# A change to a kernel

A Trainium2 kernel in Tile. Each change is traced through the code before it is run; then its result is given, and at the end why.

## The inputs

From the reference program:

~~~python
D_MODEL = 1024
BATCH = 1
SEQ = 512
DEPTH = 1
GRID_W = 64
HEAD_DIM = 64
A_HEADS = D_MODEL // (2 * HEAD_DIM)
A_KV_HEADS = A_HEADS // 4
A_WINDOW = 128
A_BLOCK = 128
B_HEADS = D_MODEL // (2 * HEAD_DIM)
B_KH_MAX = 8
B_KW = 16
D_FF = 4 * D_MODEL
EPS = 1e-6
A_WIDTH = A_HEADS * HEAD_DIM
A_KV_WIDTH = A_KV_HEADS * HEAD_DIM
B_WIDTH = B_HEADS * HEAD_DIM
IN_WIDTH = A_WIDTH + 2 * A_KV_WIDTH + 3 * B_WIDTH + 2 * D_MODEL
DEPTH_2 = 2
N_HEADS = D_MODEL // 128
QK_NOPE_DIM = 64
QK_ROPE_DIM = 32
QK_HEAD_DIM = QK_NOPE_DIM + QK_ROPE_DIM
V_HEAD_DIM = 64
ATTN_WIDTH = N_HEADS * V_HEAD_DIM
Q_LORA_RANK = D_MODEL // 4
KV_LORA_RANK = D_MODEL // 4
ROPE_THETA = 10000.0
Q_BLOCK = 128
FOURIER_WIDTH = D_MODEL // 2
FOURIER_GROUP_DIM = 128
N_FOURIER_GROUPS = FOURIER_WIDTH // FOURIER_GROUP_DIM
N_BRANCHES = 2
NORM_EPS = 1e-6
IN_WIDTH_2 = (Q_LORA_RANK + KV_LORA_RANK + QK_ROPE_DIM + ATTN_WIDTH
            + 2 * FOURIER_WIDTH + N_BRANCHES * D_MODEL)
def setup_inputs(seed=0):
    out = dict(first_inputs(seed))
    for name, value in second_inputs(seed + 1).items():
        if name != "x":
            out[name + "_2"] = value
    return out
def setup_inputs(seed=0):
    import zlib
    import numpy as np
    out = dict(_drawn_inputs(seed))
    spreads = {}
    factors = {'norm_mix': 8.0,
     'b_gate': 8.0,
     'sink': 8.0,
     'rpb': 6.852,
     'norm_mlp': 3.139,
     'norm_final': 2.822,
     'norm_g_2': 4.31,
     'q_latent_g_2': 8.0,
     'kv_latent_g_2': 8.0,
     'w_uq_2': 3.374,
     'q_head_g_2': 8.0,
     'k_head_g_2': 8.0,
     'b_merge_2': 8.0}
    for name, (base, spread) in spreads.items():
        noise = np.random.default_rng([zlib.crc32(name.encode()), seed]).standard_normal(out[name].shape)
        drawn = base * np.exp(spread * noise) if base else spread * noise
        out[name] = __import__('jax').numpy.asarray(drawn.astype(out[name].dtype))
    for name, factor in factors.items():
        out[name] = (out[name] * factor).astype(out[name].dtype)
    return out
~~~

## The kernel

This version passes the check below. Parts that the changes do not touch are left out, as marked.

~~~python
from collections import deque
import numpy as np
import concourse.bass as bass
import concourse.tile as tile
from concourse import mybir
F32 = mybir.dt.float32
F32R = mybir.dt.float32r
I32 = mybir.dt.int32
AF = mybir.ActivationFunctionType
ALU = mybir.AluOpType
AX = mybir.AxisListType
S, D = 512, 1024
EPS = 1e-6
NEG = -1e30
NSLOT = 20
def _r(a, n):
    return np.arange(a, a + n)
def plan():
    u = []
    def add(key, name, layer, rows, cols):
        u.append((key, name, layer, rows, cols))
    def win1(key, cols):
        add(key, "w_in", 0, _r(0, 1024), cols)
    def heads_a(base, p):
        return np.concatenate([_r(base + 64 * p, 64), _r(base + 64 * (p + 4), 64)])
    win1("kA", _r(512, 128))
    win1("vA", _r(640, 128))
    for p in range(4):
        win1(f"qA{p}", heads_a(0, p))
# ... lines 30 to 37 stand in the diff
        add(f"pA{jj}", "w_proj_a", 0, rows_a, _r(256 * jj, 256))
    for jj in range(4):
        win1(f"gB{2 * jj}", _r(3328 + 256 * jj, 128))
        add(f"pB{jj}", "w_proj_b", 0, _r(0, 512), _r(256 * jj, 256))
        win1(f"gB{2 * jj + 1}", _r(3328 + 256 * jj + 128, 128))
    for j in range(8):
        add(f"wo{j}", "w_out", 0, _r(0, 1024), _r(128 * j, 128))
    for h in range(2):
        for f in range(16):
            add(f"up{h}_{f}", "w_up", 0, _r(0, 1024), _r(2048 * h + 128 * f, 128))
        for j in range(8):
            for e in range(2):
                add(f"dn{h}_{j}_{e}", "w_down", 0, _r(2048 * h + 1024 * e, 1024), _r(128 * j, 128))
    for l in range(2):
        L = f"L{l}"
        def win2(key, c0, n=128, r0=0, nr=1024):
            add(L + key, "w_in_2", l, _r(r0, nr), _r(c0, n))
# ... lines 55 to 61 left out
        kn = np.concatenate([_r(128 * h, 64) for h in range(8)])
        add(L + "kn", "w_ukv_2", l, _r(0, 256), kn)
        add(L + "q0", "w_uq_2", l, _r(0, 256), _r(0, 384))
        add(L + "vv", "w_ukv_2", l, _r(0, 256), kn + 64)
        add(L + "q1", "w_uq_2", l, _r(0, 256), _r(384, 384))
# ... lines 67 to 72 left out
        for g0, nm, w in ((2080, "a", "w_attn_proj_2"), (3104, "f", "w_fourier_proj_2")):
# ... lines 74 to 80 left out
def unit_cols(u):
    key, name, layer, rows, cols = u
# ... lines 83 to 97 left out
class Kern:
# ... lines 99 to 105 left out
        self.raw, self.hl = {}, {}
        self.n_dma = self.n_split = 0
        self.cur = -1
    def act(self, out, in_, func=AF.Copy, scale=1.0, bias=None, accum=None):
        kw = {}
        if bias is not None:
            kw["bias"] = bias
        if accum is not None:
            kw["accum_out"] = accum
        self.nc.scalar.activation(out=out, in_=in_, func=func, scale=scale, **kw)
    def tt(self, out, a, b, op, eng=None):
        (eng or self.nc.vector).tensor_tensor(out=out, in0=a, in1=b, op=op)
    def ts(self, out, a, s1, op0, s2=None, op1=None, eng=None):
        kw = {} if op1 is None else {"op1": op1}
        (eng or self.nc.vector).tensor_scalar(out=out, in0=a, scalar1=s1, scalar2=s2, op0=op0, **kw)
    def stt(self, out, a, s, b, op0, op1):
        self.nc.vector.scalar_tensor_tensor(out=out, in0=a, scalar=s, in1=b, op0=op0, op1=op1)
    def mm3(self, ps, w, x, start, stop, **kw):
        (wh, wl), (xh, xl) = w, x
        mm = self.nc.tensor.matmul
        mm(ps, lhsT=wh, rhs=xh, start=start, stop=False, **kw)
        mm(ps, lhsT=wh, rhs=xl, start=False, stop=False, **kw)
        mm(ps, lhsT=wl, rhs=xh, start=False, stop=stop, **kw)
    def split(self, hi, lo, src, scale=None, eng=None):
        if scale is None:
            self.act(hi, src)
            self.tt(lo, src, hi.bitcast(F32), ALU.subtract, eng)
        else:
            self.act(hi, src, scale=scale)
            self.stt(lo, src, scale, hi.bitcast(F32), ALU.mult, ALU.subtract)
    def attach(self, gen, main_ns, n_steps):
        self.finish_side()
        self.side, self.credit = gen, 0.0
        self.spacing = main_ns / max(n_steps, 1)
# ... lines 140 to 154 left out
            t = self.wraw.tile([128, 1024], F32, name="wraw", tag="wraw")
# ... lines 156 to 159 left out
    def emit_split(self, upto):
        while self.n_split < min(upto, len(self.units)):
# ... lines 162 to 165 left out
            raw = self.raw.pop(i)
# ... lines 167 to 181 left out
    def slot(self, base=False):
        s = next(x for x in self.free if not base or any(x is r for r in self.R))
        self.free = deque(x for x in self.free if x is not s)
        return s
    def give(self, *slots):
        self.free.extend(slots)
    def tmp(self):
        return self.tmps.tile([128, 512], F32, name="tmp", tag="tmp")
    def ps(self, tag):
        return self.psum[tag].tile([128, 512], F32, name="ps_" + tag, tag=tag)
    def gcol(self, name, i=0, n=1):
        c = GC[name][0] + i
        return self.gv[:, c:c + n]
# ... lines 195 to 204 left out
    def transposes(self, ps, srcs, m=128):
        for i, s in enumerate(srcs):
            self.nc.tensor.transpose(ps[0:m, 128 * i:128 * i + 128], s, self.ident)
# ... lines 208 to 212 left out
    def rsqrt(self, out, v, n):
        y, a = self.nw[:, 0, 0:n], self.nw[:, 1, 0:n]
        self.ts(y.bitcast(I32), v.bitcast(I32), -0.5, ALU.mult, 1597463007.0, ALU.add)
        for i in range(3):
            self.tt(a, y, y, ALU.mult)
            self.stt(a, a, -0.5, v, ALU.mult, ALU.mult)
            self.stt(out if i == 2 else y, a, 1.5, y, ALU.add, ALU.mult)
    def bcast(self, dst, r4):
        ps = self.ps("t")
        for t in range(4):
            self.nc.tensor.matmul(
                ps[:, 128 * t:128 * t + 128], lhsT=r4[:, t:t + 1].to_broadcast([128, 128]),
                rhs=self.ident, start=True, stop=True, skip_group_check=True)
        self.act(dst, ps)
    def small(self, name, n):
        return self.sm.tile([128, n], F32, name=name)
    def run(self):
        tc, nc = self.tc, self.nc
        from contextlib import ExitStack
        with ExitStack() as st:
            def pool(name, bufs, **kw):
                return st.enter_context(tc.tile_pool(name=name, bufs=bufs, **kw))
            cst = pool("cst", 1)
            self.sm = pool("sm", 1)
            self.raw_bufs = 2
            self.wraw = pool("wraw", self.raw_bufs)
# ... lines 239 to 241 left out
            self.psum = {
                "mm": pool("ps_mm", 3, space=P), "s": pool("ps_s", 2, space=P),
                "t": pool("ps_t", 2, space=P), "pv": pool("ps_pv", 1, space=P),
# ... lines 245 to 247 left out
            self.ident = cst.tile([128, 128], F32, name="ident")
            self.gv = cst.tile([128, NG], F32, name="gv")
            self.rope = cst.tile([128, 2, 4, 32], F32, name="rope")
            self.ones = cst.tile([128, 2], F32, name="ones")
            self.nw = cst.tile([128, 2, 32], F32, name="nw")
            self.cd = cst.tile([128, 2, 256], F32R, name="cd")
# ... lines 254 to 260 stand in the diff
            nc.vector.memset(self.ones, 1.0)
            with tc.tile_pool(name="p0", bufs=1) as p0:
                self.start(p0)
            with tc.tile_pool(name="p1", bufs=1) as p1:
                self.block1(p1)
            with tc.tile_pool(name="pm", bufs=1) as pm:
                extra = [pm.tile([128, 2, 512], F32R, name=f"M{i}") for i in range(6)]
                self.give(*extra)
                self.mlp()
                self.free = deque(x for x in self.free if all(x is not e for e in extra))
            with tc.tile_pool(name="p2", bufs=1) as p2:
                self.alloc2(p2)
                for l in range(2):
                    self.layer(l)
    def start(self, p0):
# ... lines 276 to 283 stand in the diff
            if t == 1:
                nc.sync.dma_start(out=self.gv, in_=self.d["gv"])
                self.emit_dma(1)
        self.emit_dma(2)
        self.xg = [self.slot() for _ in range(8)]
# ... lines 289 to 323 stand in the diff
                    x = self.xg[kk]
                    self.mm3(self.first[k][:, cols], (wt[:, 0, c:c + 128], wt[:, 1, c:c + 128]),
                             (x[:, 0, cols], x[:, 1, cols]), kk == 0, kk == 7, skip_group_check=True)
        self.cur = 2
        nc.sync.dma_start(out=self.rope, in_=self.d["rope"])
        for j in range(4, 8):
            nc.sync.dma_start(out=self.xsp[j], in_=self.A[j])
        self.ts(self.bgh, self.gv[:, GC["bg"][0]:GC["bg"][0] + 48], 0.5, ALU.mult)
    def block1(self, p1):
        nc = self.nc
        xg = self.xg
        self.PT = [p1.tile([128, 2, 1536], F32R, name=f"PT{i}") for i in range(2)]
        self.SP = [p1.tile([128, 1280], F32, name=f"SP{i}") for i in range(2)]
# ... lines 337 to 344 stand in the diff
            wt = self.w(key)
# ... lines 346 to 378 stand in the diff
            self.act(v[:, :, :, 0:64], src)
            self.tt(v[:, :, :, 64:128], src, v[:, :, :, 0:64].bitcast(F32), ALU.subtract)
            return s
# ... lines 382 to 388 stand in the diff
        def run_a():
            for p in range(4):
                yield from self.pair1(0, p, qA[p], kA, vA)
            self.give(kA, vA)
            for p in range(4):
                qB, kB, vB = kvB[p]
# ... lines 395 to 408 stand in the diff
        for jj in range(4):
            wt = self.w(f"pA{jj}")
            for e in range(2):
                ps = self.ps("mm")
                self.mtile2(ps, wt, e, qA)
                a = self.MA[2 * jj + e]
                self.stt(a, a, 1.0, ps, ALU.add, ALU.mult)
            self.w_after()
        self.give(*qA)
        yB = [q for q, _, _ in kvB]
# ... lines 419 to 425 stand in the diff
        self.give(*m)
    def load_bias(self, n):
        if n < 16:
            self.nc.sync.dma_start(out=self.BI[n % 2], in_=self.d["bias"][n])
# ... lines 430 to 439 stand in the diff
            g = self.n_head + h
            if i == 0:
# ... lines 442 to 452 stand in the diff
            nc.vector.tensor_tensor_reduce(
                out=o, in0=ps[:, 0:w], in1=bi[:, boff[i]:boff[i] + w], scale=1.0,
                scalar=sink if br == 0 else -3e38, op0=ALU.add, op1=ALU.max,
                accum_out=st[:, i:i + 1])
            self.ts(st[:, 4 + i:5 + i], st[:, i:i + 1], -1.0, ALU.mult)
            self.act(o, o, AF.Exp, bias=st[:, 4 + i:5 + i], accum=st[:, 8 + i:9 + i])
            l = st[:, 8 + i:9 + i]
            if br == 0:
                self.act(st[:, 12 + i:13 + i], st[:, 4 + i:5 + i], AF.Exp, bias=sink)
                self.tt(st[:, 16 + i:17 + i], l, st[:, 12 + i:13 + i], ALU.add)
                l = st[:, 16 + i:17 + i]
            nc.vector.reciprocal(out=st[:, 20 + i:21 + i], in_=l)
            self.ts(o, o, st[:, 20 + i:21 + i], ALU.mult)
        def T(n):
# ... lines 467 to 515 stand in the diff
        m = []
        for jj in range(4):
            pw = None
            for e in range(2):
                j = 2 * jj + e
                wt = self.w(f"{gk}{j}")
                ps = self.ps("mm")
                self.mtile(ps, wt, 0, xg, 8)
                th = self.tmp()
                if scaled:
                    self.tt(th, ps, self.rb, ALU.mult)
                    self.act(th, th, AF.Tanh, scale=0.5, bias=bias[:, b0 + j:b0 + j + 1])
                else:
                    self.act(th, ps, AF.Tanh, scale=0.5, bias=bias[:, b0 + j:b0 + j + 1])
                if e == 0:
                    self.w_after()
                    pw = self.w(f"{pk}{jj}")
                if callable(y):
                    y = y()
                ps = self.ps("mm")
                self.mtile2(ps, pw, e, y)
                if final:
                    t2 = self.tmp()
                    self.stt(t2, th, 1.0, ps, ALU.add, ALU.mult)
                    self.tt(t2, t2, self.MA[j], ALU.add, nc.gpsimd)
                    s = self.slot()
                    self.split(s[:, 0, :], s[:, 1, :], t2, eng=nc.gpsimd)
                    m.append(s)
                else:
                    self.stt(self.MA[j], th, 1.0, ps, ALU.add, ALU.mult)
                self.w_after()
        return m
# ... lines 548 to 566 left out
    def w_out(self, L, scale, m, gain, last, resident):
# ... lines 568 to 570 left out
        xg = []
        for j in range(8):
            wt = self.w(f"{L}wo{j}")
# ... lines 574 to 582 left out
        self.xg = xg
    def finals(self, j):
        nc = self.nc
        ps = self.ps("t")
# ... lines 587 to 595 left out
    def mlp(self):
        nc = self.nc
        xg = self.xg
        r2 = self.small("r2", 4)
        for h in range(2):
            us = []
            for f in range(16):
                wt = self.w(f"up{h}_{f}")
                ps = self.ps("mm")
                self.mtile(ps, wt, 0, xg, 8)
                if h == 0 and f == 0:
                    pss = self.ps("s")
# ... lines 608 to 627 left out
            for j in range(8):
                ps = self.ps("mm")
                for e in range(2):
                    wt = self.w(f"dn{h}_{j}_{e}")
# ... lines 632 to 646 left out
        self.xg = nxt
    def alloc2(self, p2):
# ... lines 649 to 658 left out
        raw = self.tmps.tile([128, 512], F32, name="tmp", tag="tmp")
# ... lines 660 to 666 left out
    def layer(self, l):
# ... lines 668 to 672 left out
        L = f"L{l}"
        xg = self.xg
        G1, G2 = ("mm", "mm", "mm", "pv"), ("s", "s", "t", "t")
        r1, a1 = self.small(f"r1_{l + 1}", 4), self.small(f"a1_{l}", 4)
# ... lines 677 to 688 left out
        def natural(keys, nks, ncol, xs, tags):
            pss = [self.ps(t) for t in tags]
            k0, tot = 0, sum(nks)
            for key, nk in zip(keys, nks):
                wt = self.w(L + key)
                for k in range(nk):
                    c = k * ncol
                    for t in range(4):
                        x = xs[k0 + k]
                        ts_ = slice(128 * t, 128 * t + 128)
# ... lines 699 to 714 left out
        pss = self.ps("mm")
# ... lines 716 to 744 left out
        def uf(i):
            wt = self.w(L + f"uf{i}")
# ... lines 747 to 757 left out
        for src, g in ((qnf, f"kl_{l}"), (knf, f"ql_{l}")):
# ... lines 759 to 775 left out
        def nat2(key, ncol, cs, tags):
            wt = self.w(L + key)
            pss = [self.ps(t) for t in tags]
            for t in range(4):
                ts_ = slice(128 * t, 128 * t + 128)
# ... lines 781 to 786 left out
        for t in range(4):
            src = pk[t].rearrange("p (h d) -> p h d", h=8)
# ... lines 789 to 791 left out
            nc.vector.tensor_reduce(out=v4(hk)[:, :, t], in_=sq.rearrange("p (h d) -> p h d", h=8),
                                    axis=AX.X, op=ALU.add)
        self.w_after()
        def q_half(e, tags):
            pq = nat2(f"q{e}", 384, cqT, tags)
            for t in range(4):
# ... lines 798 to 800 left out
                nc.vector.tensor_reduce(
                    out=v4(hq)[:, 4 * e:4 * e + 4, t], in_=sq[:, 0:384].rearrange("p (h d) -> p h d", h=4),
                    axis=AX.X, op=ALU.add)
# ... lines 804 to 827 left out
        pv = nat2("vv", 512, ckvT, G1)
        V, vslots = [], []
        for t in range(4):
            s = self.slot()
            v = s.rearrange("p a b -> p (a b)").rearrange("p (h d) -> p h d", h=8)
            src = pv[t].rearrange("p (h d) -> p h d", h=8)
# ... lines 834 to 842 left out
        self.ts(hq, hq, 96.0 ** -0.5, ALU.mult)
        self.give(*cT)
        save_x(4, 8)
        zA, zF = self.A[4:8], self.A[0:4]
        def silu(key, dst):
            wt = self.w(L + key)
            ps = self.ps("mm")
            self.mtile(ps, wt, 0, xg, 8)
            t, th = self.tmp(), self.tmp()
            self.tt(t, ps, self.rb, ALU.mult)
            self.act(th, t, AF.Tanh, scale=0.5)
            self.stt(dst, th, 1.0, t, ALU.add, ALU.mult)
            self.w_after()
        self.oz = []
        self.attach(self.heads2(l, V, v4(hq), zA, prep), 11 * 5200, 8 * 4 * 2 + 8 * 4 + 6)
        for i in range(4):
            silu(f"za{i}", zA[i])
# ... lines 860 to 862 left out
        for i in range(4):
            silu(f"zf{i}", zF[i])
        bias = self.bgh[:, 16 + 16 * l:32 + 16 * l]
        fz = []
        phase = []
        def o_z():
            self.finish_side()
            self.give(*vslots)
# ... lines 871 to 878 stand in the diff
        def f_z():
            self.finish_side()
            phase[0].__exit__(None, None, None)
            return fz
        m = self.gates(L + "gf", L + "pf", f_z, xg, bias, 8, True, True)
        self.give(*fz)
# ... lines 885 to 948 stand in the diff
        def qk(h, which):
            src = self.qn if which == "q" else self.kn
            ps = self.ps("t")
            self.transposes(ps, [src[:, t, h, :] for t in range(4)], 96)
            s = self.slot()
            self.split(s[0:96, 0, :], s[0:96, 1, :], ps[0:96, :], self.gcol(f"{which}h_{l}")[0:96, :])
            sl[which, h] = s
        def Smm(n):
# ... lines 957 to 960 left out
            c = slice(128 * i, 128 * i + 128)
            self.mm3(ps, (q[0:96, 0, c], q[0:96, 1, c]), (k[0:96, 0, :], k[0:96, 1, :]), True, True)
            P = self.P[n % 4]
            r = rq[:, h, i:i + 1]
            nc.vector.tensor_reduce(out=st[:, i, 0:1], in_=ps, axis=AX.X, op=ALU.max, negate=True)
            self.tt(st[:, i, 1:2], st[:, i, 0:1], r, ALU.mult)
            self.act(P, ps, AF.Exp, scale=r, bias=st[:, i, 1:2], accum=st[:, i, 2:3])
            nc.vector.reciprocal(out=st[:, i, 3:4], in_=st[:, i, 2:3])
            self.ts(P, P, st[:, i, 3:4], ALU.mult)
            if i == 3:
                self.give(sl.pop(("q", h)), sl.pop(("k", h)))
        PTs = {}
        def T(n):
            h, i = divmod(n, 4)
            if i % 2 == 0:
                PTs[n // 2] = (self.slot(), self.slot())
            pt = PTs[n // 2]
            ps = self.ps("t")
            P = self.P[n % 4]
            self.transposes(ps, [P[:, 128 * j:128 * j + 128] for j in range(4)])
            src = ps.rearrange("p (j q) -> p j q", j=4)
            d = [x.rearrange("p a b -> p (a b)").rearrange("p (j q) -> p j q", j=4)
                 [:, :, 128 * (i % 2):128 * (i % 2) + 128] for x in pt]
            self.split(d[0], d[1], src)
        pvs = {}
        o32 = {}
        def PV(n2):
            h, half = divmod(n2, 2)
            if half == 0:
                pvs[h] = self.ps("pv")
            ps = pvs[h]
            pt = PTs.pop(n2)
            for j in range(4):
                for e in range(2):
                    x = pt[e].rearrange("p a b -> p (a b)")
                    nc.tensor.matmul(
                        ps[:, 256 * half:256 * half + 256], lhsT=V[j][:, h, :],
                        rhs=x[:, 256 * j:256 * j + 256], start=(j == 0 and e == 0),
                        stop=(j == 3 and e == 1), skip_group_check=True)
            self.give(*pt)
            if half == 0:
                return
            s = h % 2
            if s == 0:
                o32[h // 2] = self.o32[(h // 2) % 2]
            o = o32[h // 2]
            a, b = slice(64 * s, 64 * s + 64), slice(64 - 64 * s, 128 - 64 * s)
            t = self.tmp()
            self.act(t[a, :], ps[b, :])
            self.tt(o[a, :], ps[a, :], t[a, :], ALU.add)
        self.o32 = self.sq
# ... lines 1012 to 1020 stand in the diff
        qk(0, "k")
        yield
        for n in range(32 + 4):
            if n < 32:
                h, i = divmod(n, 4)
# ... lines 1026 to 1028 left out
                yield
                if i == 1 and h < 7:
                    qk(h + 1, "q")
                    yield
                if i == 2 and h < 7:
                    qk(h + 1, "k")
                    yield
            if 2 <= n < 34:
                T(n - 2)
                yield
            if n >= 4 and n % 2 == 0:
                n2 = (n - 4) // 2
                PV(n2)
                yield
                if n2 % 4 == 3:
                    fin(n2 // 4)
# ... lines 1045 to 1057 stand in the diff
    half = 16
    inv = np.float32(10000.0) ** (-np.arange(half, dtype=np.float32) / np.float32(half))
    ang = (pos.astype(np.float32)[:, None] * inv[None, :]).astype(np.float32).astype(np.float64)
    cos, sin = np.cos(ang), np.sin(ang)
    ct = np.concatenate([cos, cos], axis=1)
    sn = np.concatenate([-sin, sin], axis=1)
    rope = np.stack([ct, sn], axis=0).reshape(2, 4, 128, 32).transpose(2, 0, 1, 3)
    out["rope"] = np.ascontiguousarray(rope.astype(np.float32))
    out["ident"] = np.eye(128, dtype=np.float32)
# ... lines 1067 to 1082 stand in the diff
        dr = rk[None, :] - rq[:, None] + 7
        dc = np.clip(ck[None, :] - cq[:, None] + 15, 0, 30)
        for h in range(8):
            b[8 + h, :, off:off + w] = np.where(ok, rpb[h][dr, dc], np.float32(NEG))
    out = b[[0, 4, 1, 5, 2, 6, 3, 7] + list(range(8, 16))]
    return np.ascontiguousarray(out)
def _gains(I):
    g = np.ones((128, NG), np.float32)
# ... lines 1091 to 1093 left out
    cols = lambda a: np.asarray(a).reshape(-1, 128).T
    put("g1", cols(I["norm_mix"][0]))
    put("gm", cols(I["norm_mlp"][0]))
    put("gf", cols(I["norm_final"]))
    put("bg", cols(I["b_gate"][0]))
    put("sink", np.broadcast_to(I["sink"][0], (128, 8)))
    for l in range(2):
        put(f"g2_{l}", cols(I["norm_g_2"][l]))
        put(f"ql_{l}", cols(I["q_latent_g_2"][l]))
        put(f"kl_{l}", cols(I["kv_latent_g_2"][l]))
        put(f"bm_{l}", cols(I["b_merge_2"][l].reshape(-1)))
        for nm, src in (("q", I["q_head_g_2"][l]), ("k", I["k_head_g_2"][l])):
            g[0:64, GC[f"{nm}h_{l}"][0]] = src[0:64]
            r = np.asarray(src)[64:96]
            put(f"{nm}r_{l}", np.broadcast_to(np.concatenate([r, r[16:32], r[0:16]]), (128, 64)))
    return g
def arrays(I):
    t = _tables()
    us = plan()
    wall = np.zeros((len(us), 128, 1024), np.float32)
    for i, u in enumerate(us):
        key, name, layer, rows, cols = u
        w = I[name][layer][rows][:, cols]
        nk, nc_ = len(rows) // 128, len(cols)
        wall[i, :, 0:nk * nc_] = w.reshape(nk, 128, nc_).transpose(1, 0, 2).reshape(128, nk * nc_)
# ... lines 1119 to 1125 stand in the diff
def kernel(**inputs):
    import concourse.bacc as bacc
    from concourse.bass_utils import run_bass_kernel_spmd
    arr = arrays({k: np.asarray(v) for k, v in inputs.items()})
    nc = bacc.Bacc("TRN2", target_bir_lowering=False, num_devices=1)
    ins = {k: nc.dram_tensor(f"in_{k}", a.shape, mybir.dt.from_np(a.dtype), kind="ExternalInput").ap()
           for k, a in arr.items()}
    out = nc.dram_tensor("out", [S, D], F32, kind="ExternalOutput").ap()
# ... lines 1134 to 1136 left out
    return r.results[0]["out"].reshape(1, S, D)
~~~

## The check

Each version is built for the chip and then run in the instruction-level simulator with its race detector on. The run must end, and the outputs must be finite and agree with the reference within bounds. A version can fail by a data race, a semaphore race, a deadlock, NaN or inf, wrong values, a read of memory that it has not written, or a refusal by the build. The simulator fills memory that was never written with NaN and refuses most reads of bytes that still belong to an earlier tile. Tile gives a tile its slot at its first write; tiles of one tag take their slots in the order in which the code first writes them, while other ready work may be reordered; a deadlock over slots is found when the kernel is built. The race detector takes semaphore waits and drains, with what follows from them, as order. Queue order serves between TensorE's matmuls and transposes, except in the row-tile case below; on another engine it does not order a compute instruction's write after an earlier compute instruction's read, whatever the distance. It also counts as data races, when nothing orders them, two engines on one PSUM bank and 32-partition quadrant, reads included; two matmuls from different row tiles of one tiling mode into one bank and quadrant; and two Pool instructions in which different Q7 cores both read or both write the same 16 partitions, the cores being counted from each operand's start partition. A wait on an engine's compute instruction covers its earlier compute instructions. Most reads of SBUF or PSUM bytes last written under another tensor's name are refused, padding included.

## Change 1, to the kernel above

~~~diff
--- before.py
+++ after.py
@@ -30,8 +30,8 @@
     for j in range(8):
         win1(f"gA{j}", _r(2304 + 128 * j, 128))
     for p in range(4):
+        win1(f"vB{p}", _r(1792 + 128 * p, 128))
         win1(f"kB{p}", _r(1280 + 128 * p, 128))
-        win1(f"vB{p}", _r(1792 + 128 * p, 128))
         win1(f"qB{p}", _r(768 + 128 * p, 128))
     rows_a = np.concatenate([heads_a(0, p) for p in range(4)])
     for jj in range(4):
@@ -254,7 +254,8 @@
             self.bgh = cst.tile([128, 48], F32, name="bgh")
             self.rb = cst.tile([128, 512], F32, name="rb")
             self.ssum = [cst.tile([128, 512], F32, name=f"ssum{i}") for i in range(2)]
-            self.A = [cst.tile([128, 512], F32, name=f"A{i}") for i in range(12)]
+            self.AA = cst.tile([128, 12, 512], F32, name="AA")
+            self.A = [self.AA[:, i, :] for i in range(12)]
             self.R = [cst.tile([128, 2, 512], F32R, name=f"R{i}") for i in range(NSLOT)]
             self.MA = self.A[4:12]
             self.free = deque(self.R)
@@ -276,8 +277,7 @@
         nc = self.nc
         xn = [p0.tile([128, 1024], F32, name=f"xn{t}") for t in range(4)]
         junk = p0.tile([128, 1024], F32, name="junk")
-        ssq, r1, mh = self.small("ssq0", 4), self.small("r1_0", 4), self.small("mh", 2)
-        nc.vector.memset(mh, -0.5)
+        ssq, r1 = self.small("ssq0", 4), self.small("r1_0", 4)
         nc.sync.dma_start(out=self.ident, in_=self.d["ident"])
         for t in range(4):
             nc.sync.dma_start(out=xn[t], in_=self.d["x"][128 * t:128 * t + 128, :])
@@ -289,35 +289,29 @@
         keys = ("kA", "vA", "qA0")
         self.first = {k: self.ps("mm") for k in keys}
         for hf in range(2):
-            c2, cols = slice(2 * hf, 2 * hf + 2), slice(256 * hf, 256 * hf + 256)
-            for t in (2 * hf, 2 * hf + 1):
-                self.act(junk, xn[t], AF.Square, accum=ssq[:, t:t + 1])
-            self.ts(r1[:, c2], ssq[:, c2], 1.0 / D, ALU.mult, EPS, ALU.add)
-            self.tt(r1[:, c2], r1[:, c2], mh, ALU.pow, nc.gpsimd)
+            cols = slice(256 * hf, 256 * hf + 256)
             pss = [self.ps(t) for t in ("s", "s", "t", "t")]
             for t in range(2):
                 for j in range(8):
                     c = 256 * (j % 2) + 128 * t
                     nc.tensor.transpose(pss[j // 2][:, c:c + 128], xn[2 * hf + t][:, 128 * j:128 * j + 128], self.ident)
-            pb = self.ps("pv")
-            for t in range(2):
-                nc.tensor.matmul(
-                    pb[:, 128 * t:128 * t + 128], lhsT=r1[:, 2 * hf + t:2 * hf + t + 1].to_broadcast([128, 128]),
-                    rhs=self.ident, start=True, stop=True, skip_group_check=True)
-            self.act(self.rb[:, cols], pb[:, 0:256])
             if hf == 0:
                 self.emit_split(1)
             for j in range(8):
                 ps = pss[j // 2][:, 256 * (j % 2):256 * (j % 2) + 256]
-                h = self.tmp()[:, 0:256]
                 s = self.xg[j]
-                self.stt(h, ps, self.gcol("g1", j), self.rb[:, cols], ALU.mult, ALU.mult)
-                self.split(s[:, 0, cols], s[:, 1, cols], h, eng=nc.gpsimd if j % 2 else None)
+                self.split(s[:, 0, cols], s[:, 1, cols], ps, self.gcol("g1", j))
                 if j % 2:
-                    for jj in (j - 1, j):
-                        self.act(self.A[jj][:, cols], pss[j // 2][:, 256 * (jj % 2):256 * (jj % 2) + 256])
+                    self.act(self.AA[:, j - 1:j + 1, cols], pss[j // 2].rearrange("p (j c) -> p j c", j=2))
             self.emit_split(3)
+            for t in (2 * hf, 2 * hf + 1):
+                self.act(junk, xn[t], AF.Square, accum=ssq[:, t:t + 1])
+            if hf == 1:
+                self.ts(r1, ssq, 1.0 / D, ALU.mult, EPS, ALU.add)
+                self.rsqrt(r1, r1, 4)
             for i, k in enumerate(keys):
+                if hf == 1 and i == 2:
+                    self.bcast(self.rb, r1)
                 wt = self.hl[i]
                 for kk in range(8):
                     c = 128 * kk
@@ -337,8 +331,8 @@
         self.BI = [p1.tile([128, 896], F32, name=f"BI{i}") for i in range(2)]
         self.st1 = [p1.tile([128, 24], F32, name=f"st1_{i}") for i in range(2)]
         self.n_head = 0
-        perm_src = lambda ps: ps.rearrange("p (r b c) -> p b r c", r=8, b=4)
-        perm_dst = lambda t: t.rearrange("p (b r c) -> p b r c", r=8, b=4)
+        by_col = lambda t: t.rearrange("p (r c) -> p c r", r=8)
+        flat_col = lambda t: t.rearrange("p (c r) -> p c r", r=8)
         def proj(key):
             if key in self.first:
                 return self.first.pop(key)
@@ -346,33 +340,33 @@
             ps = self.ps("mm")
             self.mtile(ps, wt, 0, xg, 8)
             return ps
+        def scaled(key, scale, perm):
+            ps = proj(key)
+            t = self.tmp()
+            if perm:
+                self.stt(flat_col(t), by_col(ps), scale, by_col(self.rb), ALU.mult, ALU.mult)
+            else:
+                self.stt(t, ps, scale, self.rb, ALU.mult, ALU.mult)
+            return t
         def qk(key, scale, perm):
-            ps = proj(key)
+            t = scaled(key, scale, perm)
             s = self.slot()
-            hi, lo, src = s[:, 0, :], s[:, 1, :], ps
-            if perm:
-                hi, lo, src = perm_dst(hi), perm_dst(lo), perm_src(ps)
-            self.act(hi, src, scale=scale)
-            if scale == 1.0:
-                self.tt(lo, src, hi.bitcast(F32), ALU.subtract)
-            elif perm:
-                t = self.tmp()
-                tv = perm_dst(t)
-                self.ts(tv, src, scale, ALU.mult)
-                self.tt(s[:, 1, :], t, s[:, 0, :].bitcast(F32), ALU.subtract, nc.gpsimd)
-            else:
-                self.stt(lo, src, scale, hi.bitcast(F32), ALU.mult, ALU.subtract)
+            self.split(s[:, 0, :], s[:, 1, :], t, eng=nc.gpsimd)
             self.w_after()
             return s
         def vstack(key, perm):
-            ps = proj(key)
-            t = self.tmp()
-            self.act(perm_dst(t) if perm else t, perm_src(ps) if perm else ps)
+            t = scaled(key, 1.0, perm)
             self.w_after()
             return t
-        def vstack2(t):
+        def vstack2(t, perm):
             pt = self.ps("t")
-            self.transposes(pt, [t[:, 128 * b:128 * b + 128] for b in range(4)])
+            if perm:
+                ends = self.tmp()[:, 0:128]
+                nc.vector.tensor_copy(out=ends.rearrange("p (a b) -> p a b", b=64),
+                                      in_=t.rearrange("p (a b) -> p a b", b=64)[:, 0:8:7, :])
+                self.transposes(pt, [ends] + [t[:, c:c + 128] for c in (64, 192, 320)])
+            else:
+                self.transposes(pt, [t[:, 128 * b:128 * b + 128] for b in range(4)])
             s = self.slot()
             v = s.rearrange("p a b -> p (a b)").rearrange("p (j h d) -> p j h d", j=4, h=2)
             src = pt.rearrange("p (j h d) -> p j h d", j=4, h=2)
@@ -382,7 +376,7 @@
         kA = qk("kA", 1.0, False)
         vt = vstack("vA", False)
         qA = [qk("qA0", 0.125, False)]
-        vA = vstack2(vt)
+        vA = vstack2(vt, False)
         self.load_bias(0)
         qA += [qk(f"qA{p}", 0.125, False) for p in range(1, 4)]
         kvB = []
@@ -395,14 +389,16 @@
                 yield from self.pair1(1, p, qB, kB, vB)
                 self.give(kB, vB)
         def qkv_b(p):
+            vt = vstack(f"vB{p}", True)
             kB = qk(f"kB{p}", 1.0, True)
-            vt = vstack(f"vB{p}", True)
             qB = qk(f"qB{p}", 0.125, True)
-            kvB.append((qB, kB, vstack2(vt)))
+            kvB.append((qB, kB, vstack2(vt, True)))
         self.attach(run_a(), 25 * 5200, 8 * 18)
         for j in range(8):
             ps = proj(f"gA{j}")
-            self.act(self.MA[j], ps, AF.Tanh, scale=0.5, bias=self.bgh[:, j:j + 1])
+            t = self.tmp()
+            self.tt(t, ps, self.rb, ALU.mult)
+            self.act(self.MA[j], t, AF.Tanh, scale=0.5, bias=self.bgh[:, j:j + 1])
             self.w_after()
         for p in range(4):
             qkv_b(p)
@@ -419,7 +415,7 @@
         def y_b():
             self.finish_side()
             return yB
-        m = self.gates("gB", "pB", y_b, xg, self.bgh, 8, None, True)
+        m = self.gates("gB", "pB", y_b, xg, self.bgh, 8, True, True)
         self.give(*yB)
         self.give(*xg)
         self.w_out("", 0.5, m, "gm", False, 4)
@@ -430,10 +426,12 @@
     def pair1(self, br, p, q, k, v):
         nc = self.nc
         y32 = self.tmp()
-        order = []
-        widths = (256, 384, 384, 256)
-        boff = (0, 256, 256, 640)
-        soff = (0, 256, 640, 1024)
+        if br == 0:
+            keys, widths = (0, 0, 128, 256), (256, 384, 384, 256)
+            boff, soff = (0, 256, 256, 640), (0, 256, 640, 1024)
+        else:
+            keys, widths = (0, 64, 192, 320), (192, 256, 256, 192)
+            boff = soff = (0, 192, 448, 704)
         vv = v.rearrange("p a b -> p (a b)").rearrange("p (j h d) -> p j h d", j=4, h=2)
         def S(n):
             h, i = divmod(n, 4)
@@ -442,11 +440,11 @@
                 self.load_bias(g + 1)
             rs = slice(64 * h, 64 * h + 64)
             st, sp, bi = self.st1[g % 2], self.SP[g % 2], self.BI[g % 2]
-            j0, w = max(i - 1, 0), widths[i]
+            k0, w = keys[i], widths[i]
             ps = self.ps("s")
             self.mm3(ps[:, 0:w],
                      (q[rs, 0, 128 * i:128 * i + 128], q[rs, 1, 128 * i:128 * i + 128]),
-                     (k[rs, 0, 128 * j0:128 * j0 + w], k[rs, 1, 128 * j0:128 * j0 + w]),
+                     (k[rs, 0, k0:k0 + w], k[rs, 1, k0:k0 + w]),
                      True, True)
             o = sp[:, soff[i]:soff[i] + w]
             sink = self.gcol("sink", p + 4 * h) if br == 0 else None
@@ -467,49 +465,61 @@
             h, i = divmod(n, 4)
             g = self.n_head + h
             sp, pt = self.SP[g % 2], self.PT[g % 2]
-            j0, w = max(i - 1, 0), widths[i]
-            nb = w // 128
+            w = widths[i]
             ps = self.ps("t")
-            self.transposes(ps, [sp[:, soff[i] + 128 * b:soff[i] + 128 * b + 128] for b in range(nb)])
-            s0 = (i + 1) * 128 + j0 * 256
-            src = ps[:, 0:w].rearrange("p (j q) -> p j q", j=nb)
-            dst = [pt[:, e, s0:s0 + 256 * nb].rearrange("p (j q) -> p j q", j=nb)[:, :, 0:128]
-                   for e in range(2)]
+            if br == 0:
+                nb, j0 = w // 128, max(i - 1, 0)
+                cs = [128 * b for b in range(nb)]
+                s0 = (i + 1) * 128 + j0 * 256
+            else:
+                nb, cs = 2, (0, w - 128)
+                s0 = 256 * i + 128
+            self.transposes(ps, [sp[:, soff[i] + c:soff[i] + c + 128] for c in cs])
+            src, dst = ps[:, 0:128 * nb], [pt[:, e, s0:s0 + 128 * nb] for e in range(2)]
+            if br == 0:
+                src = src.rearrange("p (j q) -> p j q", j=nb)
+                dst = [pt[:, e, s0:s0 + 256 * nb].rearrange("p (j q) -> p j q", j=nb)[:, :, 0:128]
+                       for e in range(2)]
             self.split(dst[0], dst[1], src)
         def PV(h):
             g = self.n_head + h
             pt = self.PT[g % 2]
             ps = self.ps("pv")
-            first = True
-            for j in range(4):
-                i0, i1 = max(j - 1, 0), min(j + 1, 3)
+            full = slice(0, 128)
+            if br == 0:
+                todo = []
+                for j in range(4):
+                    i0, i1 = max(j - 1, 0), min(j + 1, 3)
+                    todo.append((full, j, j * 384 + (i0 - j + 1) * 128, i0, i1 - i0 + 1))
+            else:
+                todo = [(slice(0, 64), 0, 128, 0, 1)]
+                todo += [(full, j, 256 * j, j - 1, 2) for j in (1, 2, 3)]
+                todo += [(slice(64, 128), 0, 1024, 3, 1)]
+            for n, (rows, j, c, i0, ni) in enumerate(todo):
                 for e in range(2):
-                    c = j * 384 + (i0 - j + 1) * 128
-                    w = (i1 - i0 + 1) * 128
                     nc.tensor.matmul(
-                        ps[:, 128 * i0:128 * i0 + w], lhsT=vv[:, j, h, :], rhs=pt[:, e, c:c + w],
-                        start=first, stop=(j == 3 and e == 1), skip_group_check=True)
-                    first = False
+                        ps[:, 128 * i0:128 * (i0 + ni)], lhsT=vv[rows, j, h, :], rhs=pt[rows, e, c:c + 128 * ni],
+                        start=(n == 0 and e == 0), stop=(n == len(todo) - 1 and e == 1), skip_group_check=True)
             a, b = slice(64 * h, 64 * h + 64), slice(64 - 64 * h, 128 - 64 * h)
             t = self.tmp()
             self.act(t[a, :], ps[b, :])
             o, x0, x1 = y32[a, :], ps[a, :], t[a, :]
             if br == 1:
-                o = o.rearrange("p (r b c) -> p b r c", r=8, b=4)
-                x0 = x0.rearrange("p (b r c) -> p b r c", r=8, b=4)
-                x1 = x1.rearrange("p (b r c) -> p b r c", r=8, b=4)
+                o = o.rearrange("p (r c) -> p c r", r=8)
+                x0 = x0.rearrange("p (c r) -> p c r", r=8)
+                x1 = x1.rearrange("p (c r) -> p c r", r=8)
             self.tt(o, x0, x1, ALU.add)
-        for n in range(8 + 3):
+        for n in range(8 + 4):
             if n < 8:
                 S(n)
                 yield
-            if 2 <= n < 10:
-                T(n - 2)
+            if 3 <= n < 11:
+                T(n - 3)
                 yield
-            if n in (6, 10):
-                PV(n // 6 - 1 if n == 6 else 1)
+            if n in (7, 11):
+                PV(n // 11)
                 yield
-        self.split(q[:, 0, :], q[:, 1, :], y32, eng=nc.gpsimd)
+        self.split(q[:, 0, :], q[:, 1, :], y32, eng=None if br == 1 and p == 3 else nc.gpsimd)
         self.n_head += 2
     def gates(self, gk, pk, y, xg, bias, b0, scaled, final, last_scale=None):
         nc = self.nc
@@ -871,8 +881,9 @@
             pa.__exit__(None, None, None)
             phase.append(tc.tile_pool(name=f"pf{l}", bufs=1))
             pool = phase[0].__enter__()
-            F = [pool.tile([128, 2, 1024], F32R, name=f"F{i}") for i in range(2)]
-            self.attach(self.fourier(F, r1, zF, fz), 6.8 * 7800, 13)
+            F = pool.tile([128, 2, 4, 256], F32R, name="F")
+            Y = [pool.tile([128, 2, 4, 128], F32, name=f"Y{i}") for i in range(4)]
+            self.attach(self.fourier(F, Y, r1, zF, fz), 6.8 * 7800, 13)
             return self.oz
         self.gates(L + "ga", L + "pa", o_z, xg, bias, 0, True, None)
         self.give(*self.oz)
@@ -885,64 +896,77 @@
         self.give(*xg)
         self.w_out(L, 0.25, m, "g2_1", l == 1, 0)
         self.give(*m)
-    def fourier(self, F, r1, zF, fz):
+    def fourier(self, F, Y, r1, zF, fz):
         nc = self.nc
         uT = []
         for g in range(4):
             s = self.slot()
             self.split(s[:, 0, :], s[:, 1, :], self.A[8 + g], eng=nc.gpsimd)
             uT.append(s)
-        for c in range(2):
-            raw = self.wraw.tile([128, 1024], F32, name="wraw", tag="wraw")
-            nc.sync.dma_start(out=raw, in_=self.d["dft_s"][c])
-            self.split(F[c][:, 0, :], F[c][:, 1, :], raw)
+        raw = self.wraw.tile([128, 1024], F32, name="wraw", tag="wraw")
+        nc.sync.dma_start(out=raw, in_=self.d["dft_s"])
+        flat = F.rearrange("p e r c -> p e (r c)")
+        self.split(flat[:, 0, :], flat[:, 1, :], raw)
         yield
-        view = lambda x: x.rearrange("p (k c) -> p c k", c=2)
         for gp in range(2):
-            EO = {}
+            pss = {}
+            for t in (2, 3, 0, 1):
+                ps = pss[t] = self.ps("s" if t > 1 else "t")
+                for e in range(2):
+                    ts_ = slice(128 * t, 128 * t + 128)
+                    u = uT[2 * gp + e]
+                    self.mm3(ps[:, 256 * e:256 * e + 256], (u[:, 0, ts_], u[:, 1, ts_]),
+                             (self.cd[:, 0, :], self.cd[:, 1, :]), True, True, skip_group_check=True)
+                if t == 3:
+                    yield
+            d = {}
             for t in range(2):
-                pss = []
-                for tt_ in (t + 2, t):
-                    ps = self.ps("s")
-                    for e in range(2):
-                        ts_ = slice(128 * tt_, 128 * tt_ + 128)
-                        u = uT[2 * gp + e]
-                        self.mm3(ps[:, 256 * e:256 * e + 256], (u[:, 0, ts_], u[:, 1, ts_]),
-                                 (self.cd[:, 0, :], self.cd[:, 1, :]), True, True, skip_group_check=True)
-                    pss.append(ps)
-                hi_t, E, O = self.tmp(), self.tmp(), self.tmp()
-                self.act(hi_t, pss[0], scale=r1[:, t + 2:t + 3])
-                self.stt(E, pss[1], r1[:, t:t + 1], hi_t, ALU.mult, ALU.add)
-                self.stt(O, pss[1], r1[:, t:t + 1], hi_t, ALU.mult, ALU.subtract)
-                for c, x in ((0, E), (1, O)):
-                    s = self.slot()
-                    self.split(s[:, 0, :], s[:, 1, :], x, eng=nc.gpsimd)
-                    EO[c, t] = s
-                yield
-            self.give(*uT[2 * gp:2 * gp + 2])
-            for g in (2 * gp, 2 * gp + 1):
-                ps = self.ps("t")
-                for c in range(2):
-                    wt = F[c]
-                    first = True
-                    for t in range(2):
-                        x = EO[c, t]
-                        for ab in range(2):
-                            c0 = 256 * (g % 2) + 128 * ab
-                            w0 = 512 * t + 256 * ab
-                            self.mm3(ps[:, 256 * c:256 * c + 256], (x[:, 0, c0:c0 + 128], x[:, 1, c0:c0 + 128]),
-                                     (wt[:, 0, w0:w0 + 256], wt[:, 1, w0:w0 + 256]),
-                                     first, t == 1 and ab == 1, skip_group_check=True)
-                            first = False
-                    if c == 0:
-                        yield
-                f = self.tmp()
-                self.tt(view(f), ps.rearrange("p (c k) -> p c k", c=2), view(zF[g]), ALU.mult)
+                x, sm, df = self.tmp(), self.tmp(), self.tmp()
+                self.act(x, pss[t + 2], scale=r1[:, t + 2:t + 3])
+                self.stt(sm, pss[t], r1[:, t:t + 1], x, ALU.mult, ALU.add)
+                self.stt(df, pss[t], r1[:, t:t + 1], x, ALU.mult, ALU.subtract)
+                d[t] = [v.rearrange("p (g a c) -> p a g c", g=2, a=2) for v in (sm, df)]
+            g2 = slice(2 * gp, 2 * gp + 2)
+            for ab in range(2):
+                o = 1 - ab
+                x0, x1 = d[0][0][:, ab], d[1][0][:, ab]
+                self.tt(Y[0][:, ab, g2, :], x0, x1, ALU.add)
+                self.tt(Y[2][:, ab, g2, :], x0, x1, ALU.subtract)
+                x0, x1 = d[0][1][:, ab], d[1][1][:, o]
+                self.tt(Y[1][:, ab, g2, :], x0, x1, ALU.add if ab else ALU.subtract)
+                self.tt(Y[3][:, ab, g2, :], x0, x1, ALU.subtract if ab else ALU.add)
+            yield
+        self.give(*uT)
+        ys = []
+        for r in (0, 2, 1, 3):
+            pair = []
+            for ab in range(2):
                 s = self.slot()
-                self.split(s[:, 0, :], s[:, 1, :], f, eng=nc.gpsimd)
-                fz.append(s)
-                yield
-            self.give(*EO.values())
+                self.split(s[:, 0, :], s[:, 1, :], Y[r][:, ab].rearrange("p g c -> p (g c)"),
+                           eng=nc.gpsimd if ab else None)
+                pair.append(s)
+            ys.append((r, pair))
+        f32 = {}
+        for r, pair in ys:
+            ps = self.ps("s")
+            for ab in range(2):
+                c = slice(128 * ab, 128 * ab + 128)
+                y = pair[ab]
+                self.mm3(ps, (F[:, 0, r, c], F[:, 1, r, c]), (y[:, 0, :], y[:, 1, :]), ab == 0, ab == 1)
+            f32[r] = Y[r][:, 0].rearrange("p g c -> p (g c)")
+            self.act(f32[r], ps)
+            self.give(*pair)
+            yield
+        for g in range(4):
+            ps = self.ps("t")
+            self.transposes(ps, [f32[r][:, 128 * g:128 * g + 128] for r in range(4)])
+            f = self.tmp()
+            by_r = lambda x: x.rearrange("p (k r) -> p r k", r=4)
+            self.tt(by_r(f), ps.rearrange("p (r k) -> p r k", r=4), by_r(zF[g]), ALU.mult)
+            s = self.slot()
+            self.split(s[:, 0, :], s[:, 1, :], f, eng=nc.gpsimd)
+            fz.append(s)
+            yield
     def heads2(self, l, V, rq, zA, prep):
         nc = self.nc
         sl = {}
@@ -1012,9 +1036,10 @@
         z_wait = []
         def fin(p):
             o = o32.pop(p)
-            self.tt(o, o, zA[p], ALU.mult, nc.gpsimd)
+            eng = None if p == 3 else nc.gpsimd
+            self.tt(o, o, zA[p], ALU.mult, eng)
             s = self.slot()
-            self.split(s[:, 0, :], s[:, 1, :], o, eng=nc.gpsimd)
+            self.split(s[:, 0, :], s[:, 1, :], o, eng=eng)
             self.oz.append(s)
         qk(0, "q")
         yield
@@ -1045,13 +1070,9 @@
 def _tables():
     pos = np.arange(S, dtype=np.float64)
     k = np.arange(512)
-    ang = 2 * np.pi * np.outer(np.arange(256), k) / 512
+    ang = 2 * np.pi * np.outer(np.arange(128), k) / 512
     c, s = np.cos(ang) / np.sqrt(512.0), -np.sin(ang) / np.sqrt(512.0)
-    out = {}
-    for nm, par in (("dft_e", 0), ("dft_o", 1)):
-        cc, ss = c[:, par::2], s[:, par::2]
-        out[nm] = np.concatenate(
-            [x[128 * t:128 * t + 128] for t in range(2) for x in (cc, ss)], axis=1).astype(np.float32)
+    out = {"dft_s": np.concatenate([x[:, r::4] for r in range(4) for x in (c, s)], axis=1).astype(np.float32)}
     d = np.arange(128)
     a = 2 * np.pi * np.outer(d, d) / 128
     out["dft_d"] = (np.concatenate([np.cos(a), np.sin(a)], axis=1) / np.sqrt(128.0)).astype(np.float32)
@@ -1067,16 +1088,15 @@
     return out
 def _bias(rpb):
     n = np.arange(512)
-    grid_tok = n.reshape(8, 4, 16).transpose(1, 0, 2).reshape(-1)
+    grid_tok = n.reshape(8, 64).T.reshape(-1)
     b = np.empty((16, 128, 896), np.float32)
     slopes = 2.0 ** (-np.arange(1, 9, dtype=np.float64))
-    bands = ((0, 0, 0, 256), (1, 0, 256, 384), (3, 256, 640, 256))
-    for i, k0, off, w in bands:
-        q, k = n[128 * i:128 * i + 128], n[k0:k0 + w]
-        dist = np.abs(q[:, None] - k[None, :])
+    for i, k0, off, w in ((0, 0, 0, 256), (1, 0, 256, 384), (3, 256, 640, 256)):
+        dist = np.abs(n[128 * i:128 * i + 128, None] - n[None, k0:k0 + w])
         for h in range(8):
             b[h, :, off:off + w] = np.where(dist <= 128, -slopes[h] * dist, NEG)
-        tq, tk = grid_tok[q], grid_tok[k]
+    for i, k0, off, w in ((0, 0, 0, 192), (1, 64, 192, 256), (2, 192, 448, 256), (3, 320, 704, 192)):
+        tq, tk = grid_tok[128 * i:128 * i + 128], grid_tok[k0:k0 + w]
         rq, cq, rk, ck = tq // 64, tq % 64, tk // 64, tk % 64
         start = np.clip(cq - 8, 0, 48)
         ok = (ck[None, :] >= start[:, None]) & (ck[None, :] < start[:, None] + 16)
@@ -1119,7 +1139,7 @@
     return {
         "x": np.ascontiguousarray(I["x"][0]), "wall": wall, "gv": _gains(I), "bias": _bias(I["rpb"][0]),
         "ident": t["ident"], "rope": t["rope"], "dft_d": t["dft_d"],
-        "dft_s": np.stack([t["dft_e"], t["dft_o"]]),
+        "dft_s": t["dft_s"],
     }
 def body(tc, ins, outs):
     Kern(tc, ins, outs["out"]).run()
~~~

### Trace

1. Hunks in order.
- `plan`: vB units before kB.
- `run`: twelve A tiles become views of one tile `AA`.
- `start`: the `mh`/pow path and the pv broadcast go. `xg` holds x·g1, A is copied in pairs, and `rsqrt` and `bcast` come later.
- `block1`: `scaled` multiplies by `rb`, key order is by column, `vstack2` gains `ends`, and the gates are scaled.
- `pair1`: new key ranges, PT layout and half-row matmuls, with T three steps behind.
- `o_z`/`fourier`: radix 4, with `F` and four `Y` tiles.
- `fin` and the last `pair1` split: engine choice.
- `_tables`, `_bias`, `arrays`: new tables.

2. Unit order. `qkv_b` now calls `vstack(vB)`, `qk(kB)`, `qk(qB)`, and the plan adds vB, kB, qB. They match. Steps per pair are 8+8+2=18, so eight pairs give 144 = `8 * 18`. The side pace against `kvB` is unchanged.

3. `AA` views. Who writes A before its readers? The new act writes `AA[:, j-1:j+1, cols]`, [128,2,256], from a bank viewed as [128,2,256]; for j=1 that is A0 and A1, and for j=7 it is A6 and A7. All eight are written for both halves before the `xsp` DMA of 4 to 7. `A[8..11]` get their writers later, as before. Names are consistent, since every access goes through `AA`.

4. Is r1 valid when used? `ssq` columns 0,1 are written in hf=0 and 2,3 in hf=1, and `ts(r1, ssq...)` runs only in hf=1. `rsqrt(r1, r1, 4)` aliases out and v. The last read of v is the `stt(a, a, -0.5, v)` of i=2, before the write of out. `bcast` runs at i==2, after r1, on a "t" bank whose earlier tiles were already consumed in the j loop. It precedes every reader of `rb` in code order.

5. Is every projection of unscaled x scaled exactly once? kA, vA, qA0 and the rest pass through `scaled`; gA does `tt(t, ps, self.rb)`; gB now passes `True`, whose branch multiplies by `rb`. pA and pB take y and need none. The count is complete. In `start`, `split(..., ps, gcol)` uses ScalarE and VectorE only, so GpSimd never touches PSUM. Each `stt` has one PSUM input.

6. Column order. `by_col(ps)` is [128,64,8] from (r c), and `flat_col(t)` is [128,64,8] from (c r), so t holds token index 8c+r. The bias uses `n.reshape(8, 64).T`, the same order. Block 0 has columns 0..15, whose windows reach column 22, and keys 0..191 cover columns 0..23. Block 1 needs 8..38 and keys 64..319 cover 8..39. Block 2 needs 24..54 and has 24..55. Block 3 needs 40..63 and has 320..511. Widths 192+256+256+192 = 896, the BI width, all written by `_bias`.

7. PT for br=1. T(0): s0=128, cs=(0,64), giving keys 0..127 at 128 and 64..191 at 256. T(1): s0=384, keys 64..191 at 384 and 192..319 at 512. T(2): 640 and 768. T(3): 896 holds 320..447, 1024 holds 384..511.
PV reads c=128 rows 0..63 (keys 0..63), 256..511 (keys 64..191, q0 and q1), 512..767, 768..1023, then c=1024 rows 64..127 (keys 448..511). V chunk 0 is `ends`: blocks 0 and 7, so keys 0..63 and 448..511 on the matching partitions. The other chunks start at 64, 192, 320. No key is counted twice and no unwritten byte is read.

8. Loop timing. T(0..3) are issued at n=3..6 and PV(0) at 7; T(7) is at n=10 and PV(1) at 11, where 11//11=1. SP and PT alternate per head, and each is read before its next writer in code order.

9. Do the half-row matmuls race? Rows 0:64 write ps columns 0:128 and rows 64:128 write 384:512 of the same bank and quadrants: two row tiles of one mode. Between them stand six full-row matmuls writing 0:256, 128:384 and 256:512. Full-row ones are not row tiles of that mode, so queue order serves from the first half to them and from them to the last half. Overlapping column ranges keep the scheduler from moving either end past them. The Trainium skill's PSUM page limits the collision to row tiles in flight together. The next head's PV into the single "pv" bank waits for the readers. This closes by the chain, though it is the narrowest spot.

10. Bits. The first matmul has start and M=128, so by the PSUM page it clears all four quadrants of the bank. Columns 0:128 then accumulate, and later columns overwrite at first touch. K=64 does not alter which output partitions are written.

11. Fourier algebra. With z=A−iB: sm=x_t+x_{t+2}, df=x_t−x_{t+2}. Y0 and Y2 are the sum and difference of the sm. For r=1, df0−i·df1 gives A=A0−B1 and B=B0+A1; the code subtracts at ab=0 and adds at ab=1 with `o=1-ab`. r=3 has the signs swapped. The table holds cos and −sin of m(4k+r), so A·c+B·s is the real part. `F` [128,2,4,256] flattens to 1024 per e, with r then (c,s), matching `c = 128*ab`. Transposes put r at 128r, and `by_r` sends (r,k) to 4k+r. Correct.

12. Who reads `Y[r][:, 0]` before the act overwrites it? Both splits of that r, already in `ys`, and the overlap is tracked. Yields: 1+4+4+4=13, the attach count.

13. Slots. `uT` is given back before `ys` takes 8. xg 8, oz 4 and ys 8 make 20 = NSLOT; `vslots` were given in `o_z`. Each r gives two back, then `fz` takes 4. It fits.

14. Does the "tmp" tag deadlock? At df's write for t=1, live tiles are sm0, df0, x1, sm1 and df1: five. The `tmps` buffer count is in left-out lines, so it is not decided here.

15. Space. The pf pool goes from 16 KiB to 8+16=24 KiB, opened after `pa` exits. The size of `pa` is left out, so the total cannot be formed.

16. PSUM in fourier: t=2,3 on "s" and t=0,1 on "t", two each, while the gates use "mm". No circular hold appears. `fin` with VectorE has only SBUF operands.

17. Weighing: no printed line yields a fault. The riskiest new access is the rows 64:128 matmul into the bank begun by rows 0:64, closed by the full-row matmuls of `todo` between them. What remains open is the tmp count and the pf growth. The forecast is a pass.

Verdict before the run: it passes the check (chance of passing: 73 in 100).

### Result

The version failed with a data race.

~~~text
PsumBankConflict: PSUM bank conflict (core 0): PE WRITE(ps_pv_1806) and the earlier PE WRITE(ps_pv_1806) both use PSUM bank 7, partitions 0-31, and nothing orders them: the earlier instruction is PE instruction #900 and engine PE is only synchronized with PE instructions through #881. PSUM collision: two Tensor Engine matmuls from different row tiles (stationary operands at SBUF partitions 0 and 64, tiling mode 64x128) write the same PSUM bank quadrant (partitions 0-127 and 0-127) without ordering. The PE array runs different row tiles of one tiling mode concurrently; on trn2 this is NRT error 1004 (PSUM_COLLISION) at 4 or more fp32 columns per matmul and silently wrong sums at 1-2 columns.
Prior Instruction I-1808 :  PE Matmult out=[dt.float32@ps_pv_1806_set:[[512, 128], [1, 128]]] in=[dt.float32r@PT0_417_set+1664:[[3072, 64], [1, 128]], dt.float32r@R16_119_set:[[1024, 64], [1, 128]]] start_tensor_calc=False stop_tensor_calc=False tile_size=(64, 128) tile_position=(0, 0) 
Current Instruction I-1815 :  PE Matmult out=[dt.float32@ps_pv_1806_set+384:[[512, 128], [1, 128]]] in=[dt.float32r@PT0_417_set+197632:[[3072, 64], [1, 128]], dt.float32r@R16_119_set+65536:[[1024, 64], [1, 128]]] start_tensor_calc=False stop_tensor_calc=False tile_size=(64, 128) tile_position=(64, 0) 
~~~

## Trying a fix

Both numbers in the message are TensorE writes to `ps_pv_1806`. I-1808 takes `R16` and `PT0` from partition 0 and writes columns 0:128. I-1815 takes them from partition 64 and writes 384:512. They come from the first and last entries of the br=1 `todo`, rows 0:64 and 64:128. Both are 64x128 row tiles, and each output covers partitions 0-127 of bank 7. The six full-row matmuls between them supply queue order only, and TensorE is synchronized only through #881, before #900, so step 9's chain fails. The half-row entries set it off. Every PV matmul must use all rows, with zero probability beside the foreign half of `ends`. A bias of `NEG` on 64 duplicate keys supplies that, without moving partial sums to another bank.

~~~diff
--- before.py
+++ after.py
@@ -327,7 +327,7 @@
         nc = self.nc
         xg = self.xg
-        self.PT = [p1.tile([128, 2, 1536], F32R, name=f"PT{i}") for i in range(2)]
+        self.PT = [p1.tile([128, 2, 1408], F32R, name=f"PT{i}") for i in range(2)]
         self.SP = [p1.tile([128, 1280], F32, name=f"SP{i}") for i in range(2)]
-        self.BI = [p1.tile([128, 896], F32, name=f"BI{i}") for i in range(2)]
+        self.BI = [p1.tile([128, 1024], F32, name=f"BI{i}") for i in range(2)]
         self.st1 = [p1.tile([128, 24], F32, name=f"st1_{i}") for i in range(2)]
         self.n_head = 0
@@ -431,6 +431,6 @@
             boff, soff = (0, 256, 256, 640), (0, 256, 640, 1024)
         else:
-            keys, widths = (0, 64, 192, 320), (192, 256, 256, 192)
-            boff = soff = (0, 192, 448, 704)
+            keys, widths = (0, 64, 192, 320), (256, 256, 256, 256)
+            boff = soff = (0, 256, 512, 768)
         vv = v.rearrange("p a b -> p (a b)").rearrange("p (j h d) -> p j h d", j=4, h=2)
         def S(n):
@@ -443,8 +443,12 @@
             k0, w = keys[i], widths[i]
             ps = self.ps("s")
-            self.mm3(ps[:, 0:w],
-                     (q[rs, 0, 128 * i:128 * i + 128], q[rs, 1, 128 * i:128 * i + 128]),
-                     (k[rs, 0, k0:k0 + w], k[rs, 1, k0:k0 + w]),
-                     True, True)
+            parts = [(0, k0, w)]
+            if br == 1 and i in (0, 3):
+                parts = [(0, k0, 128), (128, k0 + 64, 128)]
+            for c0, ks, kw in parts:
+                self.mm3(ps[:, c0:c0 + kw],
+                         (q[rs, 0, 128 * i:128 * i + 128], q[rs, 1, 128 * i:128 * i + 128]),
+                         (k[rs, 0, ks:ks + kw], k[rs, 1, ks:ks + kw]),
+                         True, True, skip_group_check=True)
             o = sp[:, soff[i]:soff[i] + w]
             sink = self.gcol("sink", p + 4 * h) if br == 0 else None
@@ -471,8 +475,8 @@
                 nb, j0 = w // 128, max(i - 1, 0)
                 cs = [128 * b for b in range(nb)]
-                s0 = (i + 1) * 128 + j0 * 256
+                s0 = i * 128 + j0 * 256
             else:
-                nb, cs = 2, (0, w - 128)
-                s0 = 256 * i + 128
+                nb, cs = 2, (0, 128)
+                s0 = 256 * i
             self.transposes(ps, [sp[:, soff[i] + c:soff[i] + c + 128] for c in cs])
             src, dst = ps[:, 0:128 * nb], [pt[:, e, s0:s0 + 128 * nb] for e in range(2)]
@@ -486,18 +490,17 @@
             pt = self.PT[g % 2]
             ps = self.ps("pv")
-            full = slice(0, 128)
             if br == 0:
                 todo = []
                 for j in range(4):
                     i0, i1 = max(j - 1, 0), min(j + 1, 3)
-                    todo.append((full, j, j * 384 + (i0 - j + 1) * 128, i0, i1 - i0 + 1))
+                    todo.append((j, j * 384 + (i0 - j) * 128, i0, i1 - i0 + 1))
             else:
-                todo = [(slice(0, 64), 0, 128, 0, 1)]
-                todo += [(full, j, 256 * j, j - 1, 2) for j in (1, 2, 3)]
-                todo += [(slice(64, 128), 0, 1024, 3, 1)]
-            for n, (rows, j, c, i0, ni) in enumerate(todo):
+                todo = [(0, 0, 0, 1)]
+                todo += [(j, 256 * j - 128, j - 1, 2) for j in (1, 2, 3)]
+                todo += [(0, 896, 3, 1)]
+            for n, (j, c, i0, ni) in enumerate(todo):
                 for e in range(2):
                     nc.tensor.matmul(
-                        ps[:, 128 * i0:128 * (i0 + ni)], lhsT=vv[rows, j, h, :], rhs=pt[rows, e, c:c + 128 * ni],
+                        ps[:, 128 * i0:128 * (i0 + ni)], lhsT=vv[:, j, h, :], rhs=pt[:, e, c:c + 128 * ni],
                         start=(n == 0 and e == 0), stop=(n == len(todo) - 1 and e == 1), skip_group_check=True)
             a, b = slice(64 * h, 64 * h + 64), slice(64 - 64 * h, 128 - 64 * h)
@@ -1090,5 +1093,5 @@
     n = np.arange(512)
     grid_tok = n.reshape(8, 64).T.reshape(-1)
-    b = np.empty((16, 128, 896), np.float32)
+    b = np.full((16, 128, 1024), NEG, np.float32)
     slopes = 2.0 ** (-np.arange(1, 9, dtype=np.float64))
     for i, k0, off, w in ((0, 0, 0, 256), (1, 0, 256, 384), (3, 256, 640, 256)):
@@ -1096,5 +1099,6 @@
         for h in range(8):
             b[h, :, off:off + w] = np.where(dist <= 128, -slopes[h] * dist, NEG)
-    for i, k0, off, w in ((0, 0, 0, 192), (1, 64, 192, 256), (2, 192, 448, 256), (3, 320, 704, 192)):
+    for i, k0, off, w in ((0, 0, 0, 64), (0, 64, 128, 128), (1, 64, 256, 256),
+                          (2, 192, 512, 256), (3, 320, 768, 128), (3, 448, 960, 64)):
         tq, tk = grid_tok[128 * i:128 * i + 128], grid_tok[k0:k0 + w]
         rq, cq, rk, ck = tq // 64, tq % 64, tk // 64, tk % 64
~~~

All PV matmuls now use 128 rows, so no two row tiles meet in the pv bank. The masked duplicates get probability zero and add nothing to the row sum. `S` now runs two groups in one bank on the same row tile, and the first is complete before the second clears the bits. `BI` grows by 1 KiB in all, while dropping 128 unused columns from each half of `PT` frees 2 KiB. The later fourier phase, unproven, holds most of the remaining risk. Chance of passing: 80 in 100.

The patched version passed the check.

The run confirms that full-row matmuls in `PV` clear the conflict with correct values; the patched version was not run on a chip. The patch cures the fault: no PV matmul is a half-row tile now. It gives up the 192-column end blocks in `S` for masked 256-column ones and a wider `BI`. "Every PV matmul must use all rows" is too strong, since a covering wait or separate banks would also do. The `PT` cut was not proven necessary.

## Why change 1 failed

The deciding rule stands in the check, the message and the Trainium skill's PSUM page: two matmuls from different row tiles of one tiling mode may not write one bank and quadrant unless something beyond queue order separates them. Before the change every lhsT in `PV` was `vv[:, j, h, :]` over 128 rows, so queue order served.

Whether a chip would be harmed is not settled: the skill forbids simultaneous access and leaves synchronization to software, yet says matmuls start and complete in program order.

The trace in hindsight. Step 9 reached the exact pair and closed it wrongly. It said "Full-row ones are not row tiles of that mode, so queue order serves from the first half to them and from them to the last half", and assumed that two queue-order links compose into an order between the row tiles. The stated check grants queue order between TensorE's matmuls and transposes "except in the row-tile case below" and takes waits and drains, with what follows from them, as order. `todo` puts no instruction of another engine between its ends that depends on the first half-row matmuls, so a wait between them (on the PT writes, say) need not cover them; that was visible before the run.

The step also cited the PSUM page as limiting collisions to tiles in flight together, and passed over its sentence that software must ensure the synchronization. Overlapping columns fix issue order, which the check does not take as order across row tiles.

Step 17 repeated the closure as the verdict. Step 12 has a slip that did not decide the run: only the `ab` = 0 split reads `Y[r][:, 0]`, while the other reads `Y[r][:, 1]`. Steps 7 and 10 (PT offsets, key halves, M=128) hold on a recount, but correct values do not bear on this rule. The `tmp` count and the pf growth, left open in steps 14 and 15, stopped neither the build nor the run of the patched version, which leaves `fourier` as the change made it.

To carry over. When matmuls from different row tiles of one tiling mode, here operands sliced to partitions 0:64 and 64:128, write one PSUM bank and quadrant, look between them for a drain or for a semaphore wait that covers the first. Full-array matmuls queued between them do not count as order for this checker, and disjoint output columns do not separate them.
